# A change to a kernel

A Trainium2 kernel in Tile. Each change is traced through the code before it is run; then its result is given, and at the end why.

## The inputs

From the reference program:

~~~python
D_MODEL = 2048
BATCH = 1
SEQ = 256
DEPTH = 1
NUM_MIXERS = 2
N_GLA_LAYERS = (DEPTH + NUM_MIXERS - 1) // NUM_MIXERS
N_GDN_LAYERS = DEPTH // NUM_MIXERS
EPS = 1e-6
CHUNK = 64
PLE_DIM = 256
D_FF = ((8 * D_MODEL + 3 * 256 - 1) // (3 * 256)) * 256
GLA_HEADS = 4
GLA_DK = D_MODEL // (2 * GLA_HEADS)
GLA_DV = D_MODEL // GLA_HEADS
GLA_KEY_DIM = GLA_HEADS * GLA_DK
GLA_VAL_DIM = GLA_HEADS * GLA_DV
GLA_GATE_RANK = 16
GLA_GATE_NORM = 16.0
GLA_PROJ = 2 * GLA_KEY_DIM + 2 * GLA_VAL_DIM + 2 * GLA_GATE_RANK
GDN_QK_HEADS = D_MODEL // 128
GDN_V_HEADS = 2 * GDN_QK_HEADS
GDN_DK = 128
GDN_DV = 128
GDN_KEY_DIM = GDN_QK_HEADS * GDN_DK
GDN_VAL_DIM = GDN_V_HEADS * GDN_DV
GDN_CONV_DIM = 2 * GDN_KEY_DIM + GDN_VAL_DIM
CONV_W = 5
GDN_PROJ = GDN_CONV_DIM + GDN_VAL_DIM + 4 * GDN_V_HEADS
HEAD_DIM = 64
A_HEADS = 8
A_WIDTH = A_HEADS * HEAD_DIM
CHUNK_2 = 128
B_WIDTH = 768
CONV_WIDTH = 3
DILATION_PATTERNS = ((128, 1), (512, 4), (2048, 16))
D_FF_2 = 4 * D_MODEL
def setup_inputs(seed=0):
    out = dict(first_inputs(seed))
    for name, value in second_inputs(seed + 1).items():
        if name != "x":
            out[name + "_2"] = value
    return out
def setup_inputs(seed=0):
    import zlib
    import numpy as np
    out = dict(_drawn_inputs(seed))
    spreads = {}
    factors = {'ple_norm': 5.79,
     'attn_norm_2': 2.733,
     'q_norm_2': 44.828,
     'k_norm_2': 42.734,
     'mlp_norm_2': 11.393,
     'sgu_b_2': 4.743}
    for name, (base, spread) in spreads.items():
        noise = np.random.default_rng([zlib.crc32(name.encode()), seed]).standard_normal(out[name].shape)
        drawn = base * np.exp(spread * noise) if base else spread * noise
        out[name] = __import__('jax').numpy.asarray(drawn.astype(out[name].dtype))
    for name, factor in factors.items():
        out[name] = (out[name] * factor).astype(out[name].dtype)
    return out
~~~

## The kernel

This version passes the check below.

~~~python
from collections import deque
from contextlib import ExitStack
import concourse.bass as bass
import concourse.tile as tile
from concourse import mybir
from concourse._compat import with_exitstack
from concourse.masks import make_identity
F32 = mybir.dt.float32
F32R = mybir.dt.float32r
BF16 = mybir.dt.bfloat16
I32 = mybir.dt.int32
U8 = mybir.dt.uint8
AF = mybir.ActivationFunctionType
ALU = mybir.AluOpType
AX = mybir.AxisListType
PSUM = bass.MemoryType.PSUM
P = 128
T = 256
D = 2048
DFF = 5632
DFF2 = 8192
EPS = 1e-6
NEG = -1.0e30
LOOKAHEAD = 4
RAW_BUFS = 6
WAIT = 1
class Act:
    def __init__(self, nkt):
        self.nkt = nkt
        self.tiles = {}
        self.ready = [False] * nkt
@with_exitstack
def block_kernel(
    ctx: ExitStack,
    tc: tile.TileContext,
    x, p, mixer_norm, gla_w_in, gla_w_gate_up, gla_b_gate, gla_out_norm, gla_w_out,
    ffn_norm, ffn_w_in, ffn_w_out, ple_norm, ple_w_gate, ple_w_proj, final_norm,
    attn_norm_2, w_in_2, sgu_w_2, sgu_b_2, conv_w_2, q_norm_2, k_norm_2, w_out_2,
    mlp_norm_2, w_mlp_in_2, w_mlp_out_2, out,
):
    nc = tc.nc
    x, p, out = x[0], p[0, 0], out[0]
    gla_w_in, gla_w_out = gla_w_in[0], gla_w_out[0]
    ffn_w_in, ffn_w_out = ffn_w_in[0], ffn_w_out[0]
    ple_w_gate, ple_w_proj = ple_w_gate[0], ple_w_proj[0]
    w_in_2, w_out_2 = w_in_2[0], w_out_2[0]
    w_mlp_in_2, w_mlp_out_2 = w_mlp_in_2[0], w_mlp_out_2[0]
    const = ctx.enter_context(tc.tile_pool(name="const", bufs=1))
    small = ctx.enter_context(tc.tile_pool(name="small", bufs=20))
    slots = ctx.enter_context(tc.tile_pool(name="slots", bufs=33))
    rawp = ctx.enter_context(tc.tile_pool(name="rawp", bufs=RAW_BUFS))
    whp = ctx.enter_context(tc.tile_pool(name="whp", bufs=LOOKAHEAD + 1))
    wlp = ctx.enter_context(tc.tile_pool(name="wlp", bufs=LOOKAHEAD + 1))
    accp = ctx.enter_context(tc.tile_pool(name="accp", bufs=4, space=PSUM))
    auxp = ctx.enter_context(tc.tile_pool(name="auxp", bufs=4, space=PSUM))
    act = nc.scalar.activation
    vtt = nc.vector.tensor_tensor
    vts = nc.vector.tensor_scalar
    stt = nc.vector.scalar_tensor_tensor
    def slot(name, shape=(P, 1024), dtype=F32):
        return slots.tile(list(shape), dtype, tag="s", name=name)
    def aux(name="aux"):
        return auxp.tile([P, 512], F32, tag="aux", name=name)
    def sm(n, name="smt"):
        return small.tile([P, 64], F32, tag="sm", name=name)[:, 0:n]
    def a_tile(a, kt, part):
        key = (kt // 4, part)
        if key not in a.tiles:
            a.tiles[key] = slot(f"xt{'hl'[part]}", dtype=F32R)
        return a.tiles[key]
    def a_ap(a, kt, n, part):
        o = (kt % 4) * T
        return a_tile(a, kt, part)[:, o:o + n * T]
    def a_lhs(a, kt, tt, part):
        o = (kt % 4) * T + tt * P
        return a.tiles[kt // 4, part][:, o:o + P]
    def split_to(a, kt, n, src, gain=None):
        hi, lo = a_ap(a, kt, n, 0), a_ap(a, kt, n, 1)
        if gain is None:
            act(hi, src, AF.Copy)
            vtt(lo, src, hi.bitcast(F32), op=ALU.subtract)
        else:
            act(hi, src, AF.Copy, scale=gain)
            stt(lo, src, gain, hi.bitcast(F32), op0=ALU.mult, op1=ALU.subtract)
        for k in range(kt, kt + n):
            a.ready[k] = True
    def transpose_pair(a, kt, n, src, gains=None):
        pt = aux("trp")
        for i in range(n):
            for tt in range(2):
                o = i * T + tt * P
                nc.tensor.transpose(pt[:, o:o + P], src(kt + i, tt), ident)
        if gains is None:
            split_to(a, kt, n, pt[:, 0:n * T])
        else:
            for i in range(n):
                split_to(a, kt + i, 1, pt[:, i * T:(i + 1) * T], gains[kt + i])
    chunks = []
    state = {"load": 0, "split": 0, "tick": 0}
    deferred = deque()
    bg = deque()
    def defer(delay, fn):
        deferred.append((state["tick"] + delay, fn))
    def step_bg():
        for g in list(bg):
            try:
                if next(g) != WAIT:
                    return True
            except StopIteration:
                bg.remove(g)
                return True
        return False
    def run_deferred(force=False):
        done = False
        while deferred and (force or deferred[0][0] <= state["tick"]):
            _, fn = deferred.popleft()
            fn()
            done = True
            if force:
                break
        return done
    def need(cond):
        while not cond():
            if not run_deferred(True) and not step_bg():
                raise AssertionError("nothing left that would make the data")
    def tick():
        state["tick"] += 1
        run_deferred()
        step_bg()
    units = []
    def unit(segs, kts, a, evac, pre=None):
        n = sum(s[2] for s in segs)
        u = {"n": n, "a": a, "evac": evac, "chunks": [], "pre": pre}
        for i in range(0, len(kts), 2):
            c = {"segs": segs, "n": n, "kts": kts[i:i + 2]}
            u["chunks"].append(len(chunks))
            chunks.append(c)
        units.append(u)
    def emit_load(i):
        c = chunks[i]
        n = c["n"]
        raw = rawp.tile([P, 2, 512], F32, tag="raw", name="raw")
        o = 0
        r0 = c["kts"][0][1]
        for w, c0, wd in c["segs"]:
            nc.sync.dma_start(
                out=raw[:, :, o:o + wd],
                in_=w[r0:r0 + 2 * P, c0:c0 + wd].rearrange("(a q) n -> q a n", q=P),
            )
            o += wd
        c["raw"] = raw
    def emit_split(i):
        c = chunks[i]
        n = c["n"]
        raw = c.pop("raw")
        hi = whp.tile([P, 2, 512], F32R, tag="wh", name="wh")
        lo = wlp.tile([P, 2, 512], F32R, tag="wl", name="wl")
        act(hi[:, :, 0:n], raw[:, :, 0:n], AF.Copy)
        vtt(lo[:, :, 0:n], raw[:, :, 0:n], hi[:, :, 0:n].bitcast(F32), op=ALU.subtract)
        c["hi"], c["lo"] = hi, lo
    def advance(i):
        while state["split"] < min(i + 1, len(chunks)):
            while state["load"] < min(state["split"] + RAW_BUFS, len(chunks)):
                if state["load"] in before_load:
                    load_x_block(before_load[state["load"]])
                emit_load(state["load"])
                state["load"] += 1
            emit_split(state["split"])
            state["split"] += 1
    def run_unit(u):
        n, a = u["n"], u["a"]
        if u["pre"] is not None:
            u["pre"]()
        acc = [accp.tile([P, 512], F32, tag="acc", name="acc") for _ in range(2)]
        nch = len(u["chunks"])
        for ci, i in enumerate(u["chunks"]):
            c = chunks[i]
            for kt, _ in c["kts"]:
                need(lambda: a.ready[kt])
            advance(i + min(LOOKAHEAD, 1 + i))
            hi, lo = c.pop("hi"), c.pop("lo")
            for j, (kt, _) in enumerate(c["kts"]):
                first = ci == 0 and j == 0
                last = ci == nch - 1 and j == len(c["kts"]) - 1
                for tt in range(2):
                    o = acc[tt][:, 0:n]
                    nc.tensor.matmul(o, lhsT=a_lhs(a, kt, tt, 0), rhs=hi[:, j, 0:n],
                                     start=first, stop=False)
                    nc.tensor.matmul(o, lhsT=a_lhs(a, kt, tt, 0), rhs=lo[:, j, 0:n],
                                     start=False, stop=False)
                    nc.tensor.matmul(o, lhsT=a_lhs(a, kt, tt, 1), rhs=hi[:, j, 0:n],
                                     start=False, stop=last)
            if ci < nch - 1:
                tick()
        u["evac"]([t[:, 0:n] for t in acc])
        tick()
    def rsqrt_mean(ss, n, inv):
        m, s, y, t, r = (sm(n, nm) for nm in ("rm", "rs", "ry", "rt", "rr"))
        vts(m, ss, inv, EPS, op0=ALU.mult, op1=ALU.add)
        act(s, m, AF.Sqrt)
        nc.vector.reciprocal(y, s)
        vtt(t, y, y, op=ALU.mult)
        vtt(t, t, m, op=ALU.mult)
        vts(t, t, -0.5, 1.5, op0=ALU.mult, op1=ALU.add)
        vtt(r, y, t, op=ALU.mult)
        return r
    def sumsq(src, ss_col):
        act(junk[:, 0:src.shape[-1]], src, AF.Square, accum_out=ss_col)
    def token_scale(ss, nb):
        s = sm(2, "ssum")
        nc.vector.tensor_reduce(
            s, ss.rearrange("q (t b) -> q t b", b=nb), axis=AX.X, op=ALU.add)
        return rsqrt_mean(s, 2, 1.0 / D)
    hs = {}
    def h_ap(tt, c, w=512):
        return hs[tt, c // 2][:, (c % 2) * 512:(c % 2) * 512 + w]
    def h_src(kt, tt):
        return hs[tt, kt // 8][:, (kt % 8) * P:(kt % 8 + 1) * P]
    def defer_block(a, c, src, gains, late=0):
        defer(2 + late, lambda: transpose_pair(a, 4 * c, 2, src, gains))
        defer(3 + late, lambda: transpose_pair(a, 4 * c + 2, 2, src, gains))
    ctx.enter_context(tc.manual_schedule())
    ident = const.tile([P, P], F32, name="ident")
    junk = const.tile([P, 512], F32, name="junk")
    vec = const.tile([P, P], F32, name="vec")
    mixg = const.tile([P, 16], F32, name="mixg")
    make_identity(nc, ident)
    mrow = slot("mrow")
    nc.scalar.dma_start(out=mrow[0:16, 0:P], in_=mixer_norm[0].rearrange("(a q) -> a q", q=P))
    xs = {}
    for tt in range(2):
        for hf in range(2):
            xs[tt, hf] = slot("xs")
    def load_x_block(c):
        for tt in range(2):
            nc.sync.dma_start(
                out=xs[tt, c // 2][:, (c % 2) * 512:(c % 2 + 1) * 512],
                in_=x[tt * P:(tt + 1) * P, c * 512:(c + 1) * 512])
    load_x_block(0)
    before_load = {1: 1, 2: 2, 4: 3}
    wg = [slot("wg"), slot("wg")]
    vrow = slot("vrow")
    r = 0
    for z in range(2):
        nc.gpsimd.memset(wg[z][0:32, :], 0.0)
        nc.gpsimd.dma_start(out=wg[z][z * 16:(z + 1) * 16, :], in_=gla_w_gate_up[0, z])
    for v in (ffn_norm, ple_norm, attn_norm_2, mlp_norm_2):
        nc.gpsimd.dma_start(out=vrow[r:r + 16, 0:P], in_=v[0].rearrange("(a q) -> a q", q=P))
        r += 16
    nc.gpsimd.dma_start(out=vrow[64:80, 0:P], in_=gla_b_gate[0].rearrange("z (a q) -> (z a) q", q=P))
    nc.gpsimd.dma_start(out=vrow[80:84, 0:P], in_=gla_out_norm[0].rearrange("(a q) -> a q", q=P))
    nc.gpsimd.dma_start(out=vrow[84:92, 0:P], in_=sgu_b_2[0])
    for i in range(2):
        nc.gpsimd.dma_start(out=vrow[92:93, i * 64:(i + 1) * 64], in_=q_norm_2)
        nc.gpsimd.dma_start(out=vrow[93:94, i * 64:(i + 1) * 64], in_=k_norm_2)
    nc.gpsimd.dma_start(out=vrow[94:112, 0:P], in_=conv_w_2[0].rearrange("i (a q) -> (i a) q", q=P))
    G_FFN = [vec[:, k:k + 1] for k in range(0, 16)]
    G_PLE = [vec[:, k:k + 1] for k in range(16, 32)]
    G_ATT = [vec[:, k:k + 1] for k in range(32, 48)]
    G_MLP = [vec[:, k:k + 1] for k in range(48, 64)]
    B_GATE = [vec[:, k:k + 1] for k in range(64, 80)]
    G_OUT = [vec[:, 80 + k % 4:81 + k % 4] for k in range(16)]
    SGU_B = vec[:, 84:92]
    GQ, GK = vec[:, 92:93], vec[:, 93:94]
    CONV = [[vec[:, 94 + i * 6 + k:95 + i * 6 + k] for k in range(6)] for i in range(3)]
    gqk = const.tile([P, 1], F32, name="gqk")
    def transpose_consts():
        pt = aux("vt")
        nc.tensor.transpose(pt[:, 0:112], vrow[0:112, 0:P], ident[0:112, 0:112])
        nc.vector.tensor_copy(vec[:, 0:112], pt[:, 0:112])
        vts(gqk, GQ, GK, 0.125, op0=ALU.mult, op1=ALU.mult)
    x_a = Act(16)
    o_a = Act(16)
    f_a = Act(16)
    G_MIX = [mixg[:, k:k + 1] for k in range(16)]
    pt = aux("mt")
    nc.tensor.transpose(pt[:, 0:16], mrow[0:16, 0:P], ident[0:16, 0:16])
    nc.vector.tensor_copy(mixg, pt[:, 0:16])
    def x_src(kt, tt):
        return xs[tt, kt // 8][:, (kt % 8) * P:(kt % 8 + 1) * P]
    ss_x = sm(8, "ssx")
    def x_steps():
        for c in range(4):
            transpose_pair(x_a, 4 * c, 2, x_src, G_MIX)
            yield
            transpose_pair(x_a, 4 * c + 2, 2, x_src, G_MIX)
            yield
        for c in range(4):
            for tt in range(2):
                sumsq(xs[tt, c // 2][:, (c % 2) * 512:(c % 2 + 1) * 512],
                      ss_x[:, tt * 4 + c:tt * 4 + c + 1])
            if c % 2:
                yield
        st["r_x"] = token_scale(ss_x, 4)
        xs.clear()
        transpose_consts()
        yield
    st = {}
    qT = [slot("qT") for _ in range(2)]
    kT = [slot("kT") for _ in range(2)]
    TF, TP = {}, {}
    have = set()
    def evac_qk(parts):
        def f(acc):
            need(lambda: "r_x" in st)
            r_x = st["r_x"]
            stg = slot("stg")
            n = sum(w for _, _, w in parts)
            for tt in range(2):
                act(stg[:, tt * 512:tt * 512 + n], acc[tt], AF.Copy, scale=r_x[:, tt:tt + 1])
            def tr(kind, f0, o):
                def g():
                    if kind == "lr":
                        ptl = aux("lrt")
                        for tt in range(2):
                            nc.tensor.transpose(ptl[:, tt * P:(tt + 1) * P],
                                                stg[:, tt * 512:tt * 512 + P], ident)
                        lrT = const.tile([32, T], F32, name="lrT")
                        nc.scalar.copy(lrT, ptl[0:32, 0:T])
                        st["lrT"] = lrT
                    else:
                        ptq = aux("qkt")
                        for i in range(2):
                            for tt in range(2):
                                b = tt * 512 + o + i * P
                                nc.tensor.transpose(ptq[:, i * T + tt * P:i * T + (tt + 1) * P],
                                                    stg[:, b:b + P], ident)
                        dst = (qT if kind == "q" else kT)[f0 // 512]
                        d0 = (f0 % 512) // P * T
                        if kind == "q":
                            act(dst[:, d0:d0 + 512], ptq, AF.Copy, scale=0.0625)
                        else:
                            nc.vector.tensor_copy(dst[:, d0:d0 + 512], ptq)
                    have.add((kind, f0))
                return g
            o = 0
            for j, (kind, f0, w) in enumerate(parts):
                defer(1 + j, tr(kind, f0, o))
                o += w
        return f
    vs = {}
    def evac_v(c):
        def f(acc):
            for tt in range(2):
                if (tt, c // 2) not in vs:
                    vs[tt, c // 2] = slot("v")
                act(vs[tt, c // 2][:, (c % 2) * 512:(c % 2 + 1) * 512], acc[tt], AF.Copy,
                    scale=st["r_x"][:, tt:tt + 1])
            have.add(("v", c))
        return f
    sil = {}
    def evac_og(c):
        def f(acc):
            s = slot("sil")
            for tt in range(2):
                act(s[:, tt * 512:(tt + 1) * 512], acc[tt], AF.Silu, scale=st["r_x"][:, tt:tt + 1])
            sil[c] = s
        return f
    def gla_gate(hp):
        while "lrT" not in st:
            yield WAIT
        ab = []
        for z in range(2):
            g = slot("TF")
            TF[z, hp] = g
            a = slot("ab")
            ab.append(a)
            for hf in range(2):
                pg = aux("gk")
                for i in range(2):
                    dl = hp * 4 + hf * 2 + i
                    nc.tensor.matmul(pg[:, i * T:(i + 1) * T], lhsT=wg[z][0:32, dl * P:(dl + 1) * P],
                                     rhs=st["lrT"], start=True, stop=True)
                for i in range(2):
                    o = (hf * 2 + i) * T
                    b = B_GATE[z * 8 + hp * 4 + hf * 2 + i]
                    act(a[:, o:o + T], pg[:, i * T:(i + 1) * T], AF.Abs, bias=b)
                    vts(g[:, o:o + T], pg[:, i * T:(i + 1) * T], b, 0.0, op0=ALU.add, op1=ALU.min)
                yield
        for a in ab:
            act(a, a, AF.Exp, scale=-1.0)
        yield
        for a in ab:
            act(a, a, AF.Ln, bias=1.0)
        yield
        for z in range(2):
            vtt(TF[z, hp], TF[z, hp], ab[z], op=ALU.subtract)
        for z in range(2):
            act(TF[z, hp], TF[z, hp], AF.Exp, scale=0.0625)
        yield
    TP_OFF = {2: 0, 4: 512, 8: 768, 16: 896, 32: 960, 64: 992}
    def totals(z, hp, h):
        if h == 1:
            t = TF[z, hp]
        else:
            t = TP[z, hp][:, TP_OFF[h]:TP_OFF[h] + 1024 // h]
        return t.rearrange("q (a b) -> q a b", b=2)
    A_t = {}
    def gla_scores(hp, h, qf, qb, kf, kb):
        ptp = aux("gp")
        for hd in range(2):
            for jt in range(2):
                o = ptp[:, (hd * 2 + jt) * P:(hd * 2 + jt + 1) * P]
                it = 1 - jt if h == 128 else jt
                if h == 0:
                    runs = [(qf, kf, None)]
                elif h == 128:
                    runs = [(qf, kf, None) if jt == 0 else (qb, kb, None)]
                else:
                    runs = [(qf, kf, 1), (qb, kb, 0)]
                for qq, kk, s in runs:
                    for d in range(2):
                        b = (hd * 2 + d) * T
                        rhs, dst = qq[:, b + it * P:b + (it + 1) * P], o
                        if s is not None:
                            rhs = rhs.rearrange("q (a b h) -> q a b h", b=2, h=h)[:, :, s, :]
                            dst = o.rearrange("q (a b h) -> q a b h", b=2, h=h)[:, :, s, :]
                        nc.tensor.matmul(dst, lhsT=kk[:, b + jt * P:b + (jt + 1) * P], rhs=rhs,
                                         start=(d == 0), stop=(d == 1))
        return ptp
    def gla_levels(hp):
        while not all((kd, f0) in have for kd in "qk" for f0 in (hp * 512, hp * 512 + 256)):
            yield WAIT
        while (1, hp) not in TF:
            yield WAIT
        A = slot("A")
        A_t[hp] = A
        q, k = qT[hp], kT[hp]
        p0 = gla_scores(hp, 0, q, None, k, None)
        qf = slot("qf")
        vtt(qf, q, TF[0, hp], op=ALU.mult)
        for z in range(2):
            TP[z, hp] = slot("TP")
        yield
        act(A[:, 0:512], p0, AF.Copy, scale=2.0)
        kf = slot("kf")
        nc.scalar.copy(kf, k)
        qb, kb = q, k
        vtt(qb, q, TF[1, hp], op=ALU.mult)
        yield
        for h in (1, 2, 4, 8, 16, 32, 64, 128):
            pp = gla_scores(hp, h, qf, qb, kf, kb)
            if h < 64:
                for z in range(2):
                    t = totals(z, hp, h)
                    n = 1024 // (2 * h)
                    vtt(TP[z, hp][:, TP_OFF[2 * h]:TP_OFF[2 * h] + n], t[:, :, 0], t[:, :, 1],
                        op=ALU.mult)
            yield
            if h == 128:
                act(A[:, 512:1024], pp, AF.Copy)
                break
            sh = [P, 1024 // (2 * h), h]
            def half(tl, s):
                return tl.rearrange("q (a b h) -> q a b h", b=2, h=h)[:, :, s, :]
            def decay(tl, s, z):
                v = half(tl, s)
                vtt(v, v, totals(z, hp, h)[:, :, 1 - s:2 - s].to_broadcast(sh), op=ALU.mult)
            decay(qf, 1, 0)
            decay(qb, 0, 1)
            yield
            decay(kf, 0, 0)
            decay(kb, 1, 1)
            lv = h.bit_length() - 1
            nc.vector.copy_predicated(A[:, 0:512], gmask[:, lv * 512:(lv + 1) * 512], pp)
            yield
        for z in range(2):
            del TF[z, hp], TP[z, hp]
        st["lv", hp] = True
        yield
    os_ = {}
    r_os = {}
    def gla_av(hp):
        while ("lv", hp) not in st:
            yield WAIT
        A = A_t.pop(hp)
        os_[hp] = [slot("o") for _ in range(2)]
        sso = sm(4, "sso")
        for hd in range(2):
            while ("v", hp * 2 + hd) not in have:
                yield WAIT
            for it in range(2):
                po = aux("po")
                for jt in range(2):
                    o = (0 if jt == it else 512) + (hd * 2 + jt) * P
                    nc.tensor.matmul(po, lhsT=A[:, o:o + P],
                                     rhs=vs[jt, hp][:, hd * 512:(hd + 1) * 512],
                                     start=(jt == 0), stop=(jt == 1))
                yield
                i = it * 2 + hd
                nc.vector.tensor_copy(os_[hp][it][:, hd * 512:(hd + 1) * 512], po)
                sumsq(po, sso[:, i:i + 1])
        yield
        for tt in range(2):
            del vs[tt, hp]
        r_os[hp] = rsqrt_mean(sso, 4, 1.0 / 512)
        yield
    def gla_out(hp):
        for hd in range(2):
            c = hp * 2 + hd
            while c not in sil or hp not in r_os:
                yield WAIT
            s = sil.pop(c)
            for it in range(2):
                o = os_[hp][it][:, hd * 512:(hd + 1) * 512]
                i = it * 2 + hd
                stt(o, o, r_os[hp][:, i:i + 1], s[:, it * 512:(it + 1) * 512],
                    op0=ALU.mult, op1=ALU.mult)
            yield
            def src(kt, tt):
                b = (kt % 8) * P
                return os_[hp][tt][:, b:b + P]
            transpose_pair(o_a, 4 * c, 2, src, G_OUT)
            yield
            transpose_pair(o_a, 4 * c + 2, 2, src, G_OUT)
            yield
    KT = lambda kts, r0=0: [(k, r0 + k * P) for k in kts]
    K16 = KT(range(16))
    QC, KC, VC, OC, LC = 0, 1024, 2048, 4096, 6144
    W = gla_w_in
    unit([(W, KC, 512)], K16, x_a, evac_qk([("k", 0, 256), ("k", 256, 256)]))
    unit([(W, LC, 32), (W, QC, 256)], K16, x_a, evac_qk([("lr", 0, 32), ("q", 0, 256)]))
    unit([(W, QC + 256, 512)], K16, x_a, evac_qk([("q", 256, 256), ("q", 512, 256)]))
    unit([(W, QC + 768, 256), (W, KC + 512, 256)], K16, x_a,
         evac_qk([("q", 768, 256), ("k", 512, 256)]))
    unit([(W, KC + 768, 256)], K16, x_a, evac_qk([("k", 768, 256)]))
    for c in range(4):
        unit([(W, VC + c * 512, 512)], K16, x_a, evac_v(c))
    for c in range(4):
        unit([(W, OC + c * 512, 512)], K16, x_a, evac_og(c))
    def load_x():
        for tt in range(2):
            for hf in range(2):
                hs[tt, hf] = slot("h")
                nc.gpsimd.dma_start(out=hs[tt, hf], in_=x[tt * P:(tt + 1) * P, hf * 1024:(hf + 1) * 1024])
    def evac_res(a, gains, key, first=None, last=True):
        def make(c):
            def f(acc):
                if c == 0 and last:
                    st[key] = sm(8, key)
                for tt in range(2):
                    vtt(h_ap(tt, c), h_ap(tt, c), acc[tt], op=ALU.add)
                if last:
                    for tt in range(2):
                        sumsq(h_ap(tt, c), st[key][:, tt * 4 + c:tt * 4 + c + 1])
                    defer_block(a, c, h_src, gains)
                    if c == 3:
                        st["r_" + key] = token_scale(st[key], 4)
            return f
        return make
    ev = evac_res(f_a, G_FFN, "ssf")
    for c in range(4):
        unit([(gla_w_out, c * 512, 512)], K16, o_a, ev(c), pre=load_x if c == 0 else None)
    def hidden_src(tl):
        def src(kt, tt):
            b = tt * 512 + (kt % 4) * P
            return tl[:, b:b + P]
        return src
    def ffn_blocks(a, b0, nb):
        for b in range(nb):
            box = {}
            def ev_gate(acc, box=box):
                s = slot("sg")
                for tt in range(2):
                    act(s[:, tt * 512:(tt + 1) * 512], acc[tt], AF.Silu,
                        scale=st["r_ssf"][:, tt:tt + 1])
                box["s"] = s
            def ev_up(acc, box=box, b=b):
                s = box["s"]
                for tt in range(2):
                    o = s[:, tt * 512:(tt + 1) * 512]
                    stt(o, acc[tt], st["r_ssf"][:, tt:tt + 1], o, op0=ALU.mult, op1=ALU.mult)
                defer_block(a, b, hidden_src(s), None)
            col = (b0 + b) * 512
            unit([(ffn_w_in, col, 512)], K16, f_a, ev_gate)
            unit([(ffn_w_in, DFF + col, 512)], K16, f_a, ev_up)
    p_a = Act(16)
    ps_ = {}
    for half, (b0, nb) in enumerate(((0, 6), (6, 5))):
        ha = Act(nb * 4)
        ffn_blocks(ha, b0, nb)
        ev = evac_res(p_a, G_PLE, "ssp", last=half == 1)
        for c in range(4):
            unit([(ffn_w_out, c * 512, 512)], KT(range(nb * 4), b0 * 512), ha, ev(c))
    e_a = Act(2)
    def load_p():
        t = slot("p")
        nc.gpsimd.dma_start(out=t.rearrange("q (t n) -> q t n", t=2)[:, :, 0:T],
                            in_=p.rearrange("(t q) n -> q t n", q=P))
        fnb = [slot("fnb") for _ in range(2)]
        for i in range(2):
            nc.gpsimd.dma_start(out=fnb[i],
                                in_=final_norm[i * 1024:(i + 1) * 1024].partition_broadcast(P))
        st["fnb"] = fnb
        defer(4, lambda: transpose_pair(e_a, 0, 2, lambda kt, tt: t[:, tt * 512 + kt * P:tt * 512 + (kt + 1) * P]))
    units[-1]["pre"] = load_p
    q_a = Act(16)
    def ev_proj(c):
        def f(acc):
            t = slot("pp")
            for tt in range(2):
                act(t[:, tt * 512:(tt + 1) * 512], acc[tt], AF.Copy)
            st["pp", c] = t
        return f
    def ev_ple(c):
        def f(acc):
            if c == 0:
                st["s1"], st["s2"] = sm(8, "s1"), sm(8, "s2")
            t = st.pop(("pp", c))
            sg = slot("sgm")
            fb = st["fnb"][c // 2][:, (c % 2) * 512:(c % 2 + 1) * 512]
            for tt in range(2):
                o = sg[:, tt * 512:(tt + 1) * 512]
                act(o, acc[tt], AF.Sigmoid, scale=st["r_ssp"][:, tt:tt + 1])
            for tt in range(2):
                o = sg[:, tt * 512:(tt + 1) * 512]
                h = h_ap(tt, c)
                vtt(o, o, t[:, tt * 512:(tt + 1) * 512], op=ALU.mult)
                vtt(h, h, o, op=ALU.add)
                sumsq(h, st["s1"][:, tt * 4 + c:tt * 4 + c + 1])
            for tt in range(2):
                h = h_ap(tt, c)
                vtt(h, h, fb, op=ALU.mult)
                sumsq(h, st["s2"][:, tt * 4 + c:tt * 4 + c + 1])
            defer_block(q_a, c, h_src, G_ATT, 3)
            if c == 3:
                r1 = token_scale(st["s1"], 4)
                s2 = sm(2, "ssum")
                nc.vector.tensor_reduce(
                    s2, st["s2"].rearrange("q (t b) -> q t b", b=4), axis=AX.X, op=ALU.add)
                vtt(s2, s2, r1, op=ALU.mult)
                vtt(s2, s2, r1, op=ALU.mult)
                r2 = rsqrt_mean(s2, 2, 1.0 / D)
                rr = sm(2, "rr2")
                vtt(rr, r1, r2, op=ALU.mult)
                st["r1"], st["rr2"] = r1, rr
        return f
    for c in range(4):
        unit([(ple_w_proj, c * 512, 512)], KT(range(2)), e_a, ev_proj(c))
        unit([(ple_w_gate, c * 512, 512)], K16, p_a, ev_ple(c))
    n_block1 = len(units)
    y_a = Act(16)
    reg = {}
    def reg_ap(kind, tt, o, w):
        if (kind, tt) not in reg:
            reg[kind, tt] = slot(kind)
        return reg[kind, tt][:, o:o + w]
    REGIONS = [("u", 0, 512), ("av", 512, 1024), ("bb", 1024, 1792), ("bc", 1792, 2560),
               ("bx", 2560, 3328), ("q", 3328, 4096), ("k", 4096, 4864), ("vv", 4864, 5632)]
    def ev_in2(c0, n, then=None):
        def f(acc):
            rr = st["rr2"]
            for tt in range(2):
                sc = rr[:, tt:tt + 1]
                for kind, a, b in REGIONS:
                    lo, hi = max(a, c0), min(b, c0 + n)
                    if lo >= hi:
                        continue
                    src = acc[tt][:, lo - c0:hi - c0]
                    if kind == "bx":
                        z = reg_ap("bc", tt, lo - a, hi - lo)
                        stt(z, src, sc, z, op0=ALU.mult, op1=ALU.mult)
                    elif kind == "u":
                        m = st["mix"][:, tt * 512:(tt + 1) * 512]
                        stt(m, src, sc, m, op0=ALU.mult, op1=ALU.mult)
                    else:
                        act(reg_ap(kind, tt, lo - a, hi - lo), src, AF.Copy, scale=sc)
            have.add(("in2", c0))
            if then is not None:
                then()
        return f
    amask = {}
    def make_masks():
        dif = slot("dif", dtype=I32)
        tmp = slot("tmpi", dtype=I32)
        am = slot("amask", shape=(P, 2048), dtype=BF16)
        nc.gpsimd.iota(dif[:, 0:P], pattern=[[-1, P]], base=0, channel_multiplier=1)
        nc.gpsimd.iota(dif[:, P:384], pattern=[[-1, T]], base=P, channel_multiplier=1)
        yield
        for pi, step in ((1, 4), (2, 16)):
            m = am[:, pi * 384:(pi + 1) * 384]
            vts(tmp[:, 0:384], dif[:, 0:384], step - 1, None, op0=ALU.bitwise_and)
            vts(m, tmp[:, 0:384], 0, NEG, op0=ALU.not_equal, op1=ALU.mult)
        nc.vector.memset(am[:, 0:384], 0.0)
        yield
        for pi in range(3):
            m = am[:, pi * 384:(pi + 1) * 384]
            nc.gpsimd.affine_select(out=m[:, 0:P], in_=m[:, 0:P], compare_op=ALU.is_ge, fill=NEG,
                                    base=0, pattern=[[-1, P]], channel_multiplier=1)
            nc.gpsimd.affine_select(out=m[:, P:384], in_=m[:, P:384], compare_op=ALU.is_ge, fill=NEG,
                                    base=P, pattern=[[-1, T]], channel_multiplier=1)
        nc.gpsimd.affine_select(out=am[:, P:384], in_=am[:, P:384], compare_op=ALU.is_ge, fill=NEG,
                                base=0, pattern=[[1, T]], channel_multiplier=-1)
        amask["m"] = am
        yield
    def attention():
        rn = {}
        for kd in "qk":
            ssh = sm(24, "ssh")
            for tt in range(2):
                sq = slot("sq")
                src = reg[kd, tt][:, 0:768]
                act(sq[:, 0:768], src, AF.Square)
                yield
                nc.vector.tensor_reduce(ssh[:, tt * 12:(tt + 1) * 12],
                                        sq[:, 0:768].rearrange("q (h d) -> q h d", d=64),
                                        axis=AX.X, op=ALU.add)
            yield
            rn[kd] = rsqrt_mean(ssh, 24, 1.0 / 64)
            yield
        tq = {kd: [slot(kd + "h"), slot(kd + "h")] for kd in "qk"}
        for kd in "qk":
            for tt in range(2):
                s3 = reg[kd, tt][:, 0:768].rearrange("q (h d) -> q h d", d=64)
                vtt(s3, s3, rn[kd][:, tt * 12:(tt + 1) * 12].unsqueeze(2).to_broadcast([P, 12, 64]),
                    op=ALU.mult)
                yield
        for pr in range(3):
            for kd in "qk":
                pt = aux("qkh")
                for i in range(2):
                    for tt in range(2):
                        f0 = (pr * 2 + i) * P
                        nc.tensor.transpose(pt[:, i * T + tt * P:i * T + (tt + 1) * P],
                                            reg[kd, tt][:, f0:f0 + P], ident)
                dst = tq[kd][pr // 2][:, (pr % 2) * 512:(pr % 2 + 1) * 512]
                if kd == "q":
                    act(dst, pt, AF.Copy, scale=gqk)
                else:
                    nc.vector.tensor_copy(dst, pt)
            yield
        for kd in "qk":
            for tt in range(2):
                del reg[kd, tt]
        negm, den = sm(24, "negm"), sm(24, "den")
        yt = [slot("y0"), slot("y1")]
        pipe = {}
        while ("in2", 4864) not in have or ("in2", 5376) not in have:
            yield WAIT
        def s_scores(h):
            b, o = (h % 2) * 64, (h // 2) % 4 * T
            q, k = (tq[kd][h // 8][b:b + 64, o:o + T] for kd in "qk")
            pt = aux("sc")
            nc.tensor.matmul(pt[:, 0:P], lhsT=q[:, 0:P], rhs=k[:, 0:P], start=True, stop=True)
            nc.tensor.matmul(pt[:, P:384], lhsT=q[:, P:T], rhs=k, start=True, stop=True)
            pipe["sc", h] = pt
        def s_mask(h):
            pi = h // 4
            e = slot("e")[:, 0:384]
            vtt(e, pipe.pop(("sc", h))[:, 0:384], amask["m"][:, pi * 384:(pi + 1) * 384], op=ALU.add)
            nc.vector.tensor_reduce(negm[:, h:h + 1], e[:, 0:P], axis=AX.X, op=ALU.max, negate=True)
            nc.vector.tensor_reduce(negm[:, 12 + h:13 + h], e[:, P:384], axis=AX.X, op=ALU.max,
                                    negate=True)
            pipe["e", h] = e
        def s_exp(h):
            e = pipe["e", h]
            act(e[:, 0:P], e[:, 0:P], AF.Exp, bias=negm[:, h:h + 1], accum_out=den[:, h:h + 1])
            act(e[:, P:384], e[:, P:384], AF.Exp, bias=negm[:, 12 + h:13 + h],
                accum_out=den[:, 12 + h:13 + h])
        def s_tr(h):
            e = pipe.pop(("e", h))
            pt = aux("eT")
            for i in range(3):
                nc.tensor.transpose(pt[:, i * P:(i + 1) * P], e[:, i * P:(i + 1) * P], ident)
            eT = slot("eTs")[:, 0:384]
            nc.scalar.copy(eT, pt[:, 0:384])
            pipe["eT", h] = eT
        def s_av(h):
            eT = pipe.pop(("eT", h))
            po = aux("oh")
            v = [reg["vv", tt][:, h * 64:(h + 1) * 64] for tt in range(2)]
            nc.tensor.matmul(po[:, 0:64], lhsT=eT[:, 0:P], rhs=v[0], start=True, stop=True)
            nc.tensor.matmul(po[:, 64:P], lhsT=eT[:, P:T], rhs=v[0], start=True, stop=False)
            nc.tensor.matmul(po[:, 64:P], lhsT=eT[:, T:384], rhs=v[1], start=False, stop=True)
            n = 8 if h < 8 else 4
            dst = yt[h // 8][:, 0:2 * n * 64].rearrange("q (t h d) -> q t h d", t=2, d=64)
            nc.vector.tensor_copy(dst[:, :, h % 8, :], po[:, 0:P].rearrange("q (t d) -> q t d", t=2))
        stages = [s_scores, s_mask, s_exp, s_tr, s_av]
        for s in range(12 + len(stages) - 1):
            for j in reversed(range(len(stages))):
                if 0 <= s - j < 12:
                    stages[j](s - j)
            yield
        lse, mx, al, sa, wt = sm(24, "lse"), sm(8, "mx"), sm(24, "al"), sm(8, "sa"), sm(24, "wt")
        act(lse, den, AF.Ln)
        vtt(lse, lse, negm, op=ALU.subtract)
        v4 = lambda t: t.rearrange("q (t g s) -> q t g s", t=2, g=3)
        w4 = lambda t: t.rearrange("q (t s) -> q t s", t=2)
        vtt(w4(mx), v4(lse)[:, :, 0, :], v4(lse)[:, :, 1, :], op=ALU.max)
        vtt(w4(mx), w4(mx), v4(lse)[:, :, 2, :], op=ALU.max)
        for g in range(3):
            vtt(v4(al)[:, :, g, :], v4(lse)[:, :, g, :], w4(mx), op=ALU.subtract)
        act(al, al, AF.Exp)
        yield
        vtt(w4(sa), v4(al)[:, :, 0, :], v4(al)[:, :, 1, :], op=ALU.add)
        vtt(w4(sa), w4(sa), v4(al)[:, :, 2, :], op=ALU.add)
        for g in range(3):
            vtt(v4(wt)[:, :, g, :], v4(den)[:, :, g, :], w4(sa), op=ALU.mult)
        nc.vector.reciprocal(wt, wt)
        vtt(wt, wt, al, op=ALU.mult)
        yield
        for i, n in ((0, 8), (1, 4)):
            t = yt[i][:, 0:2 * n * 64].rearrange("q (t h d) -> q t h d", t=2, d=64)
            w = wt.rearrange("q (t h) -> q t h", t=2)[:, :, i * 8:i * 8 + n]
            vtt(t, t, w.unsqueeze(3).to_broadcast([P, 2, n, 64]), op=ALU.mult)
            yield
        def y_src(kt, tt):
            pr = kt - 10
            n = 8 if pr < 4 else 4
            b = tt * n * 64 + (pr % 4) * P
            return yt[pr // 4][:, b:b + P]
        for kt in (10, 12, 14):
            transpose_pair(y_a, kt, 2, y_src)
            yield
    def conv():
        zt = slot("zt")
        nc.vector.memset(zt[:, 0:4], 0.0)
        nc.vector.memset(zt[:, 260:264], 0.0)
        tmp = slot("ctmp")
        for k in range(6):
            pt = aux("cv")
            for i, kind in enumerate(("bc", "bb")):
                for tt in range(2):
                    nc.tensor.transpose(pt[:, i * T + tt * P:i * T + (tt + 1) * P],
                                        reg[kind, tt][:, k * P:(k + 1) * P], ident)
            z = zt[:, (k % 2) * 260:(k % 2) * 260 + 260]
            t = tmp[:, (k % 2) * 512:(k % 2) * 512 + T]
            act(z[:, 4:260], pt[:, 0:T], AF.Copy)
            act(t, pt[:, 0:T], AF.Copy, scale=CONV[2][k])
            yield
            stt(t, z[:, 3:259], CONV[1][k], t, op0=ALU.mult, op1=ALU.add)
            stt(t, z[:, 2:258], CONV[0][k], t, op0=ALU.mult, op1=ALU.add)
            vtt(t, t, pt[:, T:512], op=ALU.mult)
            yield
            split_to(y_a, 4 + k, 1, t)
        yield
        for kind in ("bc", "bb"):
            for tt in range(2):
                del reg[kind, tt]
    def sgu_weights():
        w = slot("sguw")
        nc.gpsimd.dma_start(out=w.rearrange("q (h j) -> q h j", h=8),
                            in_=sgu_w_2[0].rearrange("h i j -> i h j"))
        for _ in range(2):
            yield
        nc.gpsimd.affine_select(out=w, in_=w, compare_op=ALU.is_ge, fill=0.0, base=0,
                                pattern=[[0, 8], [-1, P]], channel_multiplier=1)
        for _ in range(3):
            yield
        wt = slot("sguT")
        for b in range(2):
            pt = aux("sgt")
            for i in range(4):
                h = b * 4 + i
                nc.tensor.transpose(pt[:, i * P:(i + 1) * P], w[:, h * P:(h + 1) * P], ident)
            nc.scalar.copy(wt[:, b * 512:(b + 1) * 512], pt)
            yield
        st["sguT"] = wt
    def sgu():
        mix = slot("mix")
        for tt in range(2):
            pt = aux("sgm")
            for h in range(8):
                nc.tensor.matmul(pt[:, h * 64:(h + 1) * 64], lhsT=st["sguT"][:, h * P:(h + 1) * P],
                                 rhs=reg["av", tt][:, h * 64:(h + 1) * 64], start=True, stop=True)
            yield
            vtt(mix[:, tt * 512:(tt + 1) * 512].rearrange("q (h d) -> q h d", d=64),
                pt.rearrange("q (h d) -> q h d", d=64),
                SGU_B.unsqueeze(2).to_broadcast([P, 8, 64]), op=ALU.add)
            yield
        st["mix"] = mix
        del st["sguT"]
    def y_done():
        mix = st["mix"]
        def src(kt, tt):
            return mix[:, tt * 512 + kt * P:tt * 512 + (kt + 1) * P]
        defer_block(y_a, 0, src, None)
    def in2(c0, n, then=None, pre=None):
        unit([(w_in_2, c0, n)], K16, q_a, ev_in2(c0, n, then), pre)
    for i in range(3):
        in2(3328 + i * 512, 512, (lambda: bg.append(attention())) if i == 2 else None)
    in2(4864, 512)
    in2(5376, 256)
    for i in range(4):
        in2(1024 + i * 512, 512)
    in2(3072, 256, lambda: bg.append(conv()))
    in2(512, 512, lambda: bg.append(sgu()))
    last_u = {}
    def ev_u(acc):
        need(lambda: "mix" in st)
        ev_in2(0, 512, y_done)(acc)
    unit([(w_in_2, 0, 512)], K16, q_a, ev_u)
    m_a = Act(16)
    def ev_out2(c):
        def f(acc):
            if c == 0:
                st["ssm"] = sm(8, "ssm")
            for tt in range(2):
                h = h_ap(tt, c)
                stt(h, h, st["r1"][:, tt:tt + 1], acc[tt], op0=ALU.mult, op1=ALU.add)
            for tt in range(2):
                sumsq(h_ap(tt, c), st["ssm"][:, tt * 4 + c:tt * 4 + c + 1])
            defer_block(m_a, c, h_src, G_MLP)
            if c == 3:
                st["r_m"] = token_scale(st["ssm"], 4)
        return f
    for c in range(4):
        unit([(w_out_2, c * 512, 512)], KT([10, 11, 12, 13, 14, 15, 4, 5, 6, 7, 8, 9, 0, 1, 2, 3]),
             y_a, ev_out2(c))
    def mlp_blocks(a, b0, nb):
        for b in range(nb):
            def ev_h(acc, b=b):
                s = slot("rl")
                for tt in range(2):
                    act(s[:, tt * 512:(tt + 1) * 512], acc[tt], AF.Relu,
                        scale=st["r_m"][:, tt:tt + 1])
                for tt in range(2):
                    o = s[:, tt * 512:(tt + 1) * 512]
                    vtt(o, o, o, op=ALU.mult)
                defer_block(a, b, hidden_src(s), None)
            unit([(w_mlp_in_2, (b0 + b) * 512, 512)], K16, m_a, ev_h)
    def ev_final(c, last):
        def f(acc):
            for tt in range(2):
                h = h_ap(tt, c)
                vtt(h, h, acc[tt], op=ALU.add)
                if last:
                    nc.sync.dma_start(out=out[tt * P:(tt + 1) * P, c * 512:(c + 1) * 512], in_=h)
        return f
    for half in range(2):
        ha = Act(32)
        mlp_blocks(ha, half * 8, 8)
        for c in range(4):
            unit([(w_mlp_out_2, c * 512, 512)], KT(range(32), half * 4096), ha,
                 ev_final(c, half == 1))
    gm_t = slot("gmask", shape=(P, 4096), dtype=U8)
    gmask = gm_t
    ji, ii = slot("ji", dtype=I32), slot("ii", dtype=I32)
    nc.gpsimd.iota(ji[:, 0:P], pattern=[[0, P]], base=0, channel_multiplier=1)
    nc.gpsimd.iota(ii[:, 0:P], pattern=[[1, P]], base=0, channel_multiplier=0)
    def level_masks():
        vtt(ji[:, 0:P], ji[:, 0:P], ii[:, 0:P], op=ALU.bitwise_xor)
        for lv in range(7):
            for r4 in range(4):
                o = lv * 512 + r4 * P
                vts(gm_t[:, o:o + P], ji[:, 0:P], 1 << lv, None, op0=ALU.is_ge)
            if lv % 2:
                yield
    bg.append(x_steps())
    bg.append(level_masks())
    for hp in range(2):
        bg.append(gla_gate(hp))
    for hp in range(2):
        bg.append(gla_levels(hp))
    for job in (gla_av, gla_out):
        for hp in range(2):
            bg.append(job(hp))
    for i, u in enumerate(units):
        if i == n_block1 - 4:
            bg.append(make_masks())
            bg.append(sgu_weights())
        run_unit(u)
_INS = ["x", "p", "mixer_norm", "gla_w_in", "gla_w_gate_up", "gla_b_gate", "gla_out_norm",
        "gla_w_out", "ffn_norm", "ffn_w_in", "ffn_w_out", "ple_norm", "ple_w_gate", "ple_w_proj",
        "final_norm", "attn_norm_2", "w_in_2", "sgu_w_2", "sgu_b_2", "conv_w_2", "q_norm_2",
        "k_norm_2", "w_out_2", "mlp_norm_2", "w_mlp_in_2", "w_mlp_out_2"]
_OUTS = [((1, 256, 2048), "float32")]
def kernel(**inputs):
    import numpy as _np
    import concourse.bacc as _bacc
    import concourse.tile as _tile
    from concourse import mybir as _mybir
    from concourse.bass_utils import run_bass_kernel_spmd as _run
    nc = _bacc.Bacc("TRN2", target_bir_lowering=False, num_devices=1)
    arrays, args = {}, []
    for name in _INS:
        a = _np.ascontiguousarray(inputs[name])
        arrays[f"in_{name}_dram"] = a
        args.append(nc.dram_tensor(f"in_{name}_dram", a.shape, _mybir.dt.from_np(a.dtype), kind="ExternalInput").ap())
    for i, (shape, dtype) in enumerate(_OUTS):
        dt = _mybir.dt.from_np(_np.dtype(dtype))
        args.append(nc.dram_tensor(f"out_{i}_dram", shape, dt, kind="ExternalOutput").ap())
    with _tile.TileContext(nc) as tc:
        block_kernel(tc, *args)
    r = _run(nc, [arrays], core_ids=[0])
    got = tuple(r.results[0][f"out_{i}_dram"] for i in range(len(_OUTS)))
    return got[0]
~~~

## The check

Each version is built for the chip and then run in the instruction-level simulator with its race detector on. The run must end, and the outputs must be finite and agree with the reference within bounds. A version can fail by a data race, a semaphore race, a deadlock, NaN or inf, wrong values, a read of memory that it has not written, or a refusal by the build. The simulator fills memory that was never written with NaN and refuses most reads of bytes that still belong to an earlier tile. Tile gives a tile its slot at its first write; tiles of one tag take their slots in the order in which the code first writes them, while other ready work may be reordered; a deadlock over slots is found when the kernel is built. The race detector takes semaphore waits and drains, with what follows from them, as order. Queue order serves between TensorE's matmuls and transposes, except in the row-tile case below; on another engine it does not order a compute instruction's write after an earlier compute instruction's read, whatever the distance. It also counts as data races, when nothing orders them, two engines on one PSUM bank and 32-partition quadrant, reads included; two matmuls from different row tiles of one tiling mode into one bank and quadrant; and two Pool instructions in which different Q7 cores both read or both write the same 16 partitions, the cores being counted from each operand's start partition. A wait on an engine's compute instruction covers its earlier compute instructions. Most reads of SBUF or PSUM bytes last written under another tensor's name are refused, padding included.

## Change 1, to the kernel above

~~~diff
--- before.py
+++ after.py
@@ -224,6 +224,8 @@
     junk = const.tile([P, 512], F32, name="junk")
     vec = const.tile([P, P], F32, name="vec")
     mixg = const.tile([P, 16], F32, name="mixg")
+    nc.vector.memset(junk[:, 0:1], 1.0)
+    act(junk[:, 1:2], junk[:, 0:1], AF.Sqrt)
     make_identity(nc, ident)
     mrow = slot("mrow")
     nc.scalar.dma_start(out=mrow[0:16, 0:P], in_=mixer_norm[0].rearrange("(a q) -> a q", q=P))
@@ -280,17 +282,17 @@
         return xs[tt, kt // 8][:, (kt % 8) * P:(kt % 8 + 1) * P]
     ss_x = sm(8, "ssx")
     def x_steps():
-        for c in range(4):
-            transpose_pair(x_a, 4 * c, 2, x_src, G_MIX)
-            yield
-            transpose_pair(x_a, 4 * c + 2, 2, x_src, G_MIX)
-            yield
-        for c in range(4):
+        def squares(c):
             for tt in range(2):
                 sumsq(xs[tt, c // 2][:, (c % 2) * 512:(c % 2 + 1) * 512],
                       ss_x[:, tt * 4 + c:tt * 4 + c + 1])
-            if c % 2:
+        transpose_pair(x_a, 0, 2, x_src, G_MIX)
+        for k in range(1, 8):
+            transpose_pair(x_a, 2 * k, 2, x_src, G_MIX)
+            if k > 1:
                 yield
+            if k % 2:
+                squares(k // 2)
         st["r_x"] = token_scale(ss_x, 4)
         xs.clear()
         transpose_consts()
~~~

### Trace

1. The hunks, in the diff's order.
 - Hunk 1 adds a VectorE `memset` on `junk[:, 0:1]` and a ScalarE `Sqrt` from `junk[:, 0:1]` into `junk[:, 1:2]`, both before `make_identity`. The buffer is `junk`, [128, 512] fp32 in the `const` pool.
 - Hunk 2 rewrites `x_steps`. The eight `transpose_pair` calls stay in the order kt 0, 2, ..., 14. The `sumsq` calls move into `squares(c)`, placed among them. The yields move: none after kt 0 or kt 2, one after each later pair. It touches `xs`, `ss_x`, `junk`, tag `aux` in PSUM and the `x_a` slots.

2. Hunk 1, operands. The memset writes 4 bytes per partition of SBUF in fp32. The activation reads that column and writes the next, one element each, both in fp32 SBUF, with immediate scale and no bias given. The read has a writer under the same name: `nc.vector.memset(junk[:, 0:1], 1.0)` is the line above it. The input is 1.0, so the result is finite.

3. Hunk 1, ordering. Could the ScalarE read pass the VectorE write? They are different engines, but Tile traces the read-after-write on one tile and places the semaphore. Later writers of `junk` are the `act(junk[:, 0:src.shape[-1]], src, AF.Square, ...)` calls in `sumsq`, also traced on that tile. `junk[:, 1:2]` is never read as data. The pool is `const` with its own storage, so no slot is shared. No fault here.

4. Hunk 2, the yield points by hand. `next` number one starts with `transpose_pair(x_a, 0, 2, ...)`, which is kt 0 and 1.
 - k=1: `transpose_pair(x_a, 2, ...)`, kt 2 and 3. `if k > 1` is false, so there is no yield. `k % 2` is 1, so `squares(0)` runs.
 - k=2: `transpose_pair(x_a, 4, ...)`, kt 4 and 5. Now `k > 1` holds and the first yield is reached.
 One step of the generator therefore emits three pairs, where the old one emitted a single pair.

5. Which columns of x does that first step read? `x_src(kt, tt)` returns `xs[tt, kt // 8][:, (kt % 8) * P:(kt % 8 + 1) * P]`.
 - kt 0 to 3: `xs[tt, 0]` columns 0 to 511.
 - `squares(0)`: `xs[tt, 0][:, 0:512]`.
 - kt 4: columns 512 to 639. kt 5: columns 640 to 767.
 The last two belong to x block 1, since `load_x_block(1)` writes `xs[tt, 0][:, 512:1024]`.

6. Who has written x block 1 when that step is emitted? Outside `advance` the only call is `load_x_block(0)`, filling columns 0 to 511 of `xs[0, 0]` and `xs[1, 0]`. The others come from `before_load = {1: 1, 2: 2, 4: 3}`, consulted in `advance` as `if state["load"] in before_load`. The question is whether any `advance` precedes the first `next`.

7. The first trip of `run_unit`. `i == 0` in the final loop, and unit 0 has `pre` None. It takes `acc` tiles, then for chunk 0, kts 0 and 1, it calls `need(lambda: a.ready[kt])`. `advance(i + min(LOOKAHEAD, 1 + i))` stands after that loop.
 - `x_a.ready[0]` is False, so `need` enters its loop.
 - `run_deferred(True)` finds `deferred` empty and returns False.
 - `step_bg()` takes the first generator in `bg`. The appends are `x_steps()` first, then `level_masks()`, so it is `x_steps`.
 - `state["load"]` is 0 at this point, and no chunk or block 1 load has been emitted.
 The whole of step 4's list is emitted now.

8. Does something else write columns 512 to 767 earlier? `xs[tt, hf] = slot("xs")` only names tiles. `mrow`, `wg` and `vrow` are separate tiles of the same tag; 33 slots exist and few are in use, so nothing has been recycled into or out of the `xs` slots. Those bytes have no writer before the transposes in the code's order.

9. Could Tile put the later DMA in front of the transposes? Dependencies follow the traced accesses: the transpose is traced before the DMA to block 1, so what arises is a write-after-read edge, DMA after transpose. That fixes the wrong order rather than repairing it. The schedule is also `tc.manual_schedule()`. So the transposes for kt 4 and 5 read bytes of `xs[0, 0]` and `xs[1, 0]` that were never written, which hold the simulator's NaN fill.

10. How the old form escaped. Its first step read only kt 0 and 1, in block 0. The first `advance(0 + 1)` then loads while `load < split + 6`: at split 0, chunks 0 to 5, which passes keys 1, 2 and 4, so all three remaining x blocks are loaded before the second `next`.

11. The remaining trips of the new loop.
 - Second `next`: k=3 transposes kt 6 and 7 and yields; all blocks are loaded by then.
 - Third `next`: `squares(1)`, then k=4, kt 8 and 9. This is in order.
 - Last: k=7 transposes kt 14 and 15 and yields; then `squares(3)` and `token_scale(ss_x, 4)`. `squares` ran with c = 0, 1, 2, 3, so all eight columns of `ss_x` are written before the reduce. `xs.clear()` comes after the last read.
 `evac_qk` waits with `need(lambda: "r_x" in st)`, so the changed number of yields does not starve it.

12. PSUM in the first step: three `aux` tiles out of 4 buffers, each one bank, and `mt` from earlier already released after its copy. No deadlock arises here: each is evacuated by its own `split_to`, emitted before the next pair's transposes.

13. Weighing. One fault was found, and it lies on every schedule: the first generator step reads `xs[0, 0][:, 512:768]` before `load_x_block(1)` is emitted. It is met at the start of the kernel. The report is expected as a read of never-written memory; if only the NaN fill were noticed, it would appear as NaN, since the transposed values go through `split_to` into `x_a` and into the matmuls. The unwritten read comes first. The forecast is failure by G, with NaN as the less likely label.

Verdict before the run: it reads memory that it has not written, or goes out of bounds (chance of passing: 3 in 100).

### Result

The version produced NaN or inf.

~~~text
NonfiniteError: trp_156 has 32768 nan elements, 100%
~~~

## Trying a fix

Steps 4 to 6 and 9 found this fault. The tile `trp_156` is an `aux("trp")` tile of `transpose_pair`; 32768 elements is 128 by 256, one gained `split_to` operand `pt[:, i * T:(i + 1) * T]`, likely of kt 4. The first yield must precede that pair.

~~~diff
--- before.py
+++ after.py
@@ -289,7 +289,7 @@
         transpose_pair(x_a, 0, 2, x_src, G_MIX)
         for k in range(1, 8):
-            transpose_pair(x_a, 2 * k, 2, x_src, G_MIX)
             if k > 1:
                 yield
+            transpose_pair(x_a, 2 * k, 2, x_src, G_MIX)
             if k % 2:
                 squares(k // 2)
~~~

The first step now emits kt 0 to 3 and `squares(0)`, all in x block 0. The following `advance(1)` emits blocks 1 to 3 before the second step. The generator takes seven steps up to its final yield; `ss_x` is complete before its reduce and every kt is ready in time. It uses two `aux` tiles first, and no new tile. The remaining risk is a hidden race on `junk`, whose accesses Tile traces; a pass is expected. Chance of passing: 93 in 100.

The patched version passed the check.

The run confirms that a first step confined to x block 0 passes, on the simulator only, not on a chip. The patch cures the fault. It gives up the third pair in the first step: each pair from kt 4 on moves one step later, and each `squares` call stays in the step that it had. "The first yield must precede that pair" is too strong: emitting `load_x_block(1)` before the first step would also supply the data. The `junk` lines were not tested alone.

## Why change 1 failed

The deciding rule is the check's NaN fill together with the code's emission order: a load traced after a read gives that read no data. Before the change, a yield after the first pair protected these lines.

A chip would be harmed too (not run): by the code's order the transposes would take whatever SBUF held before x arrived.

The trace in hindsight. The cause was right, but the reported kind was the one ranked second. Steps 4 to 7 decided it. Step 13 is false where it says "The report is expected as a read of never-written memory" and "The unwritten read comes first"; the report was a `NonfiniteError`. Columns 512 to 767 in step 5 and the six chunk loads of step 10 hold on recounting. The pass of the patched version, which keeps the `junk` lines and `squares`, bears out steps 2 and 3 for the simulator. It supports steps 11 and 12 only in part, since its yields fall elsewhere and its first step emits two `aux` tiles, not three.

To carry over. When yields move in a generator that a `need` loop drives before the loads are emitted, list what its first step reads and check that each byte's load is already emitted. Bytes read before their load may be reported as NaN in the tile that their first consumer wrote, rather than as an unwritten read.
